# A change to a kernel

A Trainium2 kernel in raw Bass. Each change is traced through the code before it is run; then its result is given, and at the end why.

## The inputs

From the reference program:

~~~python
D_MODEL = 1024
BATCH = 1
SEQ = 512
DEPTH = 1
CHUNK = 64
Q_BLOCK = 128
DA_HEADS = 4
DA_HEAD_DIM = 64
DA_WIDTH = DA_HEADS * 2 * DA_HEAD_DIM
SB_HEADS = 8
SB_HEAD_DIM = 64
SB_WIDTH = SB_HEADS * SB_HEAD_DIM
MIX_WIDTH = DA_WIDTH + SB_WIDTH
IN_WIDTH = 3 * DA_WIDTH + 3 * SB_WIDTH
REL_BUCKETS = 32
REL_MAX_DIST = 128
N_GROUPS = 4
EXPERTS_PER_GROUP = 8
N_EXPERTS = N_GROUPS * EXPERTS_PER_GROUP
TOP_K = 2
EXPERT_HIDDEN = 512
MOE_BLOCK = 256
EPS = 1e-6
CTX_LEN = 256
GRID_W = 64
FOURIER_GROUPS = 4
FOURIER_GROUP_DIM = 128
FOURIER_WIDTH = FOURIER_GROUPS * FOURIER_GROUP_DIM
MLA_HEADS = 8
QK_NOPE_DIM = 64
QK_ROPE_DIM = 32
V_HEAD_DIM = 64
Q_LORA_RANK = 256
KV_LORA_RANK = 128
MIX_WIDTH_2 = FOURIER_WIDTH + MLA_HEADS * V_HEAD_DIM
KV_COL = FOURIER_WIDTH + Q_LORA_RANK
IN_WIDTH_2 = FOURIER_WIDTH + Q_LORA_RANK + KV_LORA_RANK + QK_ROPE_DIM
D_FF = -(-8 * D_MODEL // (3 * 256)) * 256
ROPE_BASE = 10000.0
NORM_EPS = 1e-6
_drawn_inputs = setup_inputs
def setup_inputs(seed=0):
    out = dict(first_inputs(seed))
    for name, value in second_inputs(seed + 1).items():
        if name != "x":
            out[name + "_2"] = value
    return out
def setup_inputs(seed=0):
    import zlib
    import numpy as np
    out = dict(_drawn_inputs(seed))
    spreads = {}
    factors = {'qn_g': 2.677,
     'kn_g': 3.153,
     'lam_q1': 62.068,
     'sb_out_g': 2.824,
     'b_router_g': 53.608,
     'b_router_e': 6.544,
     'ctx_2': 3.155,
     'g_q_a_2': 8.0,
     'g_kv_a_2': 2.978,
     'lam_k2': 2.77,
     'subln_g': 4.071,
     'g_ffn': 2.86,
     'b_ada_2': 3.83,
     'g_post_mix_2': 4.877,
     'g_pre_ffn_2': 3.261,
     'g_post_ffn_2': 4.54}
    for name, (base, spread) in spreads.items():
        noise = np.random.default_rng([zlib.crc32(name.encode()), seed]).standard_normal(out[name].shape)
        drawn = base * np.exp(spread * noise) if base else spread * noise
        out[name] = __import__('jax').numpy.asarray(drawn.astype(out[name].dtype))
    for name, factor in factors.items():
        out[name] = (out[name] * factor).astype(out[name].dtype)
    return out
~~~

## The kernel

This version passes the check below. Parts that the changes do not touch are left out, as marked.

~~~python
from contextlib import ExitStack
import numpy as np
import concourse.bass as bass
from concourse import mybir
F32 = mybir.dt.float32
F32R = mybir.dt.float32r
SBUF_BYTES = 229376
I32 = mybir.dt.int32
ALU = mybir.AluOpType
ACT = mybir.ActivationFunctionType
AX = mybir.AxisListType.X
EPS = 1e-6
NSLOT = 5
SLOT = 4096
# ... lines 15 to 20 left out
N_PARAM = 927
C_ID, C_BLK, C_ONE, C_NTRI, C_NONE, C_STRI, C_REV, C_IOTA, C_IE, C_THR, C_PERM, C_I99, C_THH, C_FOLD, C_END = (
    0, 128, 256, 384, 512, 640, 768, 896, 1024, 1056, 1064, 1192, 1200, 1208, 1272)
class Steps:
    def __init__(self, e, sem):
        self.e, self.sem, self.n = e, sem, 0
    def __call__(self, ins):
        self.n += 1
        ins.then_inc(self.sem, 1)
        self.e.wait_ge(self.sem, self.n)
def bc(a, n):
    return a.unsqueeze(len(a.shape)).to_broadcast(list(a.shape) + [n])
def mid(a, n):
    return a.unsqueeze(1).to_broadcast([a.shape[0], n, a.shape[1]])
# ... lines 35 to 46 left out
def program(nc, I, out):
    ctx = ExitStack()
    with ctx:
        body(nc, ctx, I, out)
def body(nc, ctx, I, out):
    base, end = {}, [-(-(SBUF_BYTES - nc.sbuf_bytes_remaining) // 32) * 32]
    def sb(name, shape, dt=F32):
        base[name] = end[0]
        end[0] += -(-4 * int(np.prod(shape[1:])) // 32) * 32
        assert end[0] <= SBUF_BYTES
        return nc.alloc_sbuf_tensor_at(name, shape, dt, offset=base[name])
    def again(name, shape, on, at=0):
        return nc.alloc_sbuf_tensor_at(name, shape, F32R, offset=base[on] + 4 * at)
    def sem(name):
        return ctx.enter_context(nc.semaphore(name))
    ring = sb("ring", [128, NSLOT, SLOT])
# ... lines 63 to 65 left out
    B2, B3 = B23[:, 0:4096], B23[:, 4096:12288]
# ... lines 67 to 69 left out
    PRM = sb("PRM", [128, N_PARAM + 320])
# ... lines 71 to 91 left out
    def prm(n):
        at[0] += n
        assert at[0] <= N_PARAM + 320
        return PRM[:, at[0] - n:at[0]]
# ... lines 96 to 123 left out
    brs = B3[0:4, 6144:6784]
    HH, HL = (again(n, [128, 8, 512], o) for n, o in (("HH", "B23"), ("HL", "TO")))
    dq, dk, sq, sk = (B3[:, 2048 * m:2048 * m + 2048].rearrange("p (m n) -> p m n", m=4) for m in range(4))
    dv = B1[:, 0:2048].rearrange("p (t n) -> p t n", t=4)
    sv = B1[:, 2048:4096].rearrange("p (t n) -> p t n", t=4)
    QX = ring[:, 4, :].rearrange("p (s m n) -> p s m n", s=2, m=4)
    dq1, sq1 = QX[:, 0], QX[:, 1]
    UH, UL = ([again(f"{n}{k}", [128, 1024], "ring", SLOT * 3 + 2048 * k + a) for k in range(2)] for n, a in (("UH", 0), ("UL", 1024)))
# ... lines 132 to 137 left out
    AD = [B2[:, 2048 + 512 * g:2560 + 512 * g] for g in range(3)]
# ... lines 139 to 141 left out
    oT = B2.rearrange("p (c n) -> p c n", c=8)
    LP = [TMP[:, 1280 * k:1280 * k + 1280] for k in range(2)]
    AE = [TMP[:, 2560:3840], B2[:, 0:1280], ring[:, 3, 2560:3840]]
    LH = [again("LH0", [128, 1280], "ring", SLOT * 3), again("LH1", [128, 1280], "B1")]
    LL = [again("LL0", [128, 1280], "ring", SLOT * 3 + 1280), again("LL1", [128, 1280], "TO", 512)]
    TRI = again("TRI", [128, 256], "ring", SLOT * 3 + 3840)
# ... lines 148 to 156 left out
    h2T = B3[:, 0:4096].rearrange("p (c n) -> p c n", c=8)
    LT = TMP[:, 3584:4096]
    OH = [B2[:, 512 * k:512 * k + 512].rearrange("p (t n) -> p t n", t=4) for k in range(2)]
    OHX = B2[:, 1024:1536].rearrange("p (t n) -> p t n", t=4)
    XT = [B2[:, 1536 + 1024 * k:2560 + 1024 * k].rearrange("p (c n) -> p c n", c=8) for k in range(2)]
    SL = TMP[0:64, 0:512]
    HG = [TMP[0:64, 512 + 512 * k:1024 + 512 * k] for k in range(2)]
    HT = [TMP[:, 1536 + 256 * k:1792 + 256 * k].rearrange("p (f n) -> p f n", f=4) for k in range(2)]
    YS = [TMP[:, 2048 + 512 * k:2560 + 512 * k] for k in range(2)]
    hcT = TO[:, 0:2048].rearrange("p (c n) -> p c n", c=8)
    crows = TO[:, 2048:4096].rearrange("p (t n) -> p t n", t=2)
    SI = SMI[:, 0:8].rearrange("p (j t) -> p j t", j=2)
    itf = small[:, 56:57]
    dat = [0]
    def tmp(*shape):
        n = int(np.prod(shape))
        w = TMP[:, dat[0]:dat[0] + n]
        dat[0] += n
        assert dat[0] <= 3584
        if len(shape) == 2:
            return w.rearrange("p (a b) -> p a b", a=shape[0])
        if len(shape) == 3:
            return w.rearrange("p (a b c) -> p a b c", a=shape[0], b=shape[1])
        return w
    L, L2 = tmp(4, 36), tmp(4, 36)
# ... lines 182 to 189 stand in the diff
    TX = TMP[:, 2048:2304].rearrange("p (f n) -> p f n", f=4)
    cell = small[0:1, 57:59]
    cmpx = small[0:1, 0:32]
    basex = small[:, 60:61]
    icell = SMI[0:1, 9:11]
    GB = [B3[:, 1024 * k:1024 * k + 1024] for k in range(8)]
    jc = TMP[:, 0:1024]
    hT = B1[:, :].rearrange("p (c n) -> p c n", c=8)
    DR = [B2[:, 128 * k:128 * k + 128] for k in range(4)]
    FT, FC = B3[:, 0:4096].rearrange("p (t n) -> p t n", t=4), B3[:, 4096:4352]
    Vv = B3[:, 4352:7424].rearrange("p (t n) -> p t n", t=6)
    KV = B3[:, 7424:7936]
    catT = B2.rearrange("p (c n) -> p c n", c=8)
    RC, RSn = TMP[:, 3072:3584], TMP[:, 3584:4096]
    qa = TO[:, 0:1024].rearrange("p (m n) -> p m n", m=2)
    QSQ, qden = [TMP[:, 0:512], TMP[:, 512:1024]], TMP[:, 0:512]
    QB = [ring[0:96, 3, 512 * h:512 * h + 512] for h in range(8)]
    KB = [ring[0:96, 4, 768 * h:768 * h + 768] for h in range(5)] + [TO[0:96, 1024 + 768 * h:1792 + 768 * h] for h in range(3)]
    KR = KB[0][64:96, :]
    KVc = ring[:, 4, 3840:4096]
    kraw_c, kraw = TO[:, 3328:3584], TO[:, 3584:4096]
    RT = LW[:, 0:512]
    xr, ur = TMP[:, 0:512], TMP[:, 512:1024]
    gpm = TO[:, 0:1024]
    gpf = TMP[:, 3072:4096]
    DG = [B2[:, 2048 + 512 * n:2560 + 512 * n] for n in range(4)]
    UT = [TMP[:, 0:512], TMP[:, 2048:2560]]
    AG, FS = TMP[:, 512:1536].rearrange("p (t n) -> p t n", t=4), TMP[:, 1536:2048]
    PT = [B[:, 0:3072].rearrange("p (k n) -> p k n", k=6) for B in (B1, B3)]
    E2 = [TMP[:, 768 * k:768 * k + 768] for k in range(3)]
    sc = 96.0 ** -0.5
    yt = TMP[:, 1024:2048]
    XH, XL = (again(n, [128, 8, 512], "ring", SLOT * k) for n, k in (("XH", 3), ("XL", 4)))
    WH = [again(f"WH{k}", [128, 2048], o, 0) for k, o in enumerate(("B1", "TO"))]
    WL = [again(f"WL{k}", [128, 2048], o, 2048) for k, o in enumerate(("B1", "TO"))]
    xn3 = B3[:, 4096:8192].rearrange("p (t n) -> p t n", t=4)
# ... lines 226 to 263 stand in the diff
        line_up = {I_EXP + 1: [3, 4], I_EXP + 5: [NSLOT + 2, NSLOT + 1, NSLOT]}.get(i, []) + line_up
        if i == I_IN2:
            line_up = [k for k in line_up if k < 3]
        if i == I_EXP + 57:
            line_up.remove(NSLOT + 2)
        k = line_up.pop(0)
# ... lines 270 to 276 stand in the diff
        k = where[i]
        return ring[:, k, lo:hi] if k < NSLOT else (B3[:, 0:4096], B3[:, 4096:8192], TO)[k - NSLOT][:, lo:hi]
    def slot(i, n, cols, at=0):
        return slot_at(i, at, at + n * cols).rearrange("p (c n) -> p c n", c=n)
    i1, iw, i0 = I_IN2, I_IN2 + 1, I_IN2 + 2
    W1, W0 = slot(i1, 8, 416), slot(i0, 8, 512)
    WQ = slot(iw, 2, 768)
    WKV = slot_at(iw, 1536, 2560)
    WF = slot(iw, 4, 128, 2560)
    wv = WKV[:, 512:1024]
    WO2 = [slot(I_OUT + h, 8, 512) for h in range(2)]
    slot_in = [sem(f"slot{k}_in") for k in range(NSLOT + 3)]
    x_in = [sem(f"x{t}_in") for t in range(4)]
    prm_in, cst_in, ohb_in, brow_out, tbr_in, zero_out = (
        sem(n) for n in ("prm_in", "cst_in", "ohb_in", "brow_out", "tbr_in", "zero_out"))
    eps_set, zero_set, x_rstd, xn_act, xn_dve, qg_set, brow_mm, brow_cp = (
        sem(n) for n in ("eps_set", "zero_set", "x_rstd", "xn_act", "xn_dve", "qg_set", "brow_mm", "brow_cp"))
    xT_mm, hT_hi, hT_lo, proj_hi, proj_lo, proj_mm = (
        sem(n) for n in ("xT_mm", "hT_hi", "hT_lo", "proj_hi", "proj_lo", "proj_mm"))
    dn_act, dn_mm, dqk_out, dv_out, sq_out, sk_out, sv_out = (
        sem(n) for n in ("dn_act", "dn_mm", "dqk_out", "dv_out", "sq_out", "sk_out", "sv_out"))
    tb_mm, tb_cp, lam_dot, lam_exp, lam_set, cs_exp, cs_set = (
        sem(n) for n in ("tb_mm", "tb_cp", "lam_dot", "lam_exp", "lam_set", "cs_exp", "cs_set"))
    da_s, da_max, da_exp, da_w, da_T, da_wt, da_o, od_out = (
        sem(n) for n in ("da_s", "da_max", "da_exp", "da_w", "da_T", "da_wt", "da_o", "od_out"))
    ada_mm, ada_row, ada_T, ada_mod, mod_set = (sem(n) for n in ("ada_mm", "ada_row", "ada_T", "ada_mod", "mod_set"))
    tri_set, sb_z, sb_log, sb_relu, sb_lsel, sb_split, sb_s, sb_exp, sb_asel, sb_o, sb_oT = (
        sem(n) for n in ("tri_set", "sb_z", "sb_log", "sb_relu", "sb_lsel", "sb_split", "sb_s", "sb_exp", "sb_asel", "sb_o", "sb_oT"))
    sbn_act, sbn_mm, sbn_out, od_sq, od_rs, od_nrm, od_T, od_hi, od_lo, so_hi, so_lo = (
        sem(n) for n in ("sbn_act", "sbn_mm", "sbn_out", "od_sq", "od_rs", "od_nrm", "od_T", "od_hi", "od_lo", "so_hi", "so_lo"))
    wo_hi, wo_lo, wo_mm, x1 = (sem(n) for n in ("wo_hi", "wo_lo", "wo_mm", "x1"))
    h2_sq, h2_rs, h2_T, h2c_act, h2c_dve, h2n, lg_mm, lg_cp, lg_T, rt_step, ms_set, rank_mm, s0_set = (
        sem(n) for n in ("h2_sq", "h2_rs", "h2_T", "h2c_act", "h2c_dve", "h2n", "lg_mm", "lg_cp", "lg_T", "rt_step", "ms_set", "rank_mm", "s0_set"))
    eg_sub, e2_sub, eg_exp, gate_set, si_set = (sem(n) for n in ("eg_sub", "e2_sub", "eg_exp", "gate_set", "si_set"))
# ... lines 311 to 316 stand in the diff
        sem(n) for n in ("go_dve", "go_pe", "go_act", "ov_dve", "ov_pe", "ov_act", "ov_w1", "ov_w3", "ov_w2", "ov_y", "ov_step", "ov_done"))
    spent = x_in + [prm_in, cst_in, ohb_in, brow_out, tbr_in, zero_out, eps_set, x_rstd, xn_act, xn_dve, qg_set, brow_mm, brow_cp,
                    xT_mm, hT_hi, hT_lo, proj_hi, proj_lo, proj_mm, dn_act, dn_mm, dqk_out, dv_out, sq_out, sk_out, sv_out,
                    tb_mm, tb_cp, lam_dot, lam_exp, lam_set, cs_exp, cs_set, da_s, da_max, da_exp, da_w, da_T, da_wt, da_o, od_out,
                    ada_mm, ada_row, ada_T, ada_mod, tri_set, sb_z, sb_log, sb_relu, sb_lsel, sb_split, sb_s, sb_exp,
                    sb_asel, sb_oT, sbn_act, sbn_mm, sbn_out, od_sq, od_rs, od_nrm, od_T, od_hi, od_lo, so_hi, so_lo, wo_hi, x1,
                    sb_o, wo_lo, wo_mm, h2_sq, h2_rs, h2_T, h2c_act, h2c_dve, lg_mm, lg_cp, lg_T]
    again_ = iter(spent)
    gb_in = [next(again_) for n in range(8)]
    ft_in, rope_in, out_done = (next(again_) for n in ("ft_in", "rope_in", "out_done"))
    xo, xo_act, xo_T, hT_dve, hT_act = (next(again_) for n in ("xo", "xo_act", "xo_T", "hT_dve", "hT_act"))
    qa_mm, qa_act, qa_dve, qn_mm, kv_mm, kr_act, kvn_act, kvn_mm, kvn_dve = (
        next(again_) for n in ("qa_mm", "qa_act", "qa_dve", "qn_mm", "kv_mm", "kr_act", "kvn_act", "kvn_mm", "kvn_dve"))
    qr_mm, q_dve, q_act, kr_mm, kr_dve, pos_mm, pos_act, pos_dve, tu_mm, tu_dve = (
        next(again_) for n in ("qr_mm", "q_dve", "q_act", "kr_mm", "kr_dve", "pos_mm", "pos_act", "pos_dve", "tu_mm", "tu_dve"))
    v_mm, v_act, k_mm, k_dve, k_act, kr_pool = (next(again_) for n in ("v_mm", "v_act", "k_mm", "k_dve", "k_act", "kr_pool"))
    dg_set, sp_mm, sp_cp, fi_mm, fi_cp, fc_mm, fc_cp, ft_mm, ft_cp, fo_mm, fo_cp = (
        next(again_) for n in ("dg_set", "sp_mm", "sp_cp", "fi_mm", "fi_cp", "fc_mm", "fc_cp", "ft_mm", "ft_cp", "fo_mm", "fo_cp"))
# ... lines 335 to 340 left out
    def consumed(j):
# ... lines 342 to 345 left out
        if j < I_EXP:
            return wo_lo, 4 * (j - I_WO) + 4
        if j < I_IN2:
            return (dn_mm2 if (j - I_EXP) % 3 == 2 else up_mm), (j - I_EXP) // 3 + 1
        if j == i1:
            return kv_mm, 2
        if j < I_OUT:
            return fo_mm, 4
        if j < I_GU:
            return wout_mm, 8
        if j < I_DN:
            return ws_lo, 2 * (j - I_GU) + 2
        return ws_lo, 22 + 2 * (j - I_DN) + 2
    def passes(step):
        def go(e):
            n = e.alloc_register("passes")
            e.reg_load(n, SMI[0:1, 8:9])
            with e.If_ne(n, 0):
                with e.Fori(0, e.snap(n, min_val=1, max_val=NOVF)):
                    step(e)
        return go
    def sp_pass(e):
        for s in (go_dve, go_pe, go_act):
            e.sem_inc(s, 1)
# ... lines 370 to 378 stand in the diff
        e.wait_ge(ov_y, 32)
        for s in (ov_dve, ov_pe, ov_act, ov_w1, ov_w3, ov_w2, ov_y):
# ... lines 381 to 388 stand in the diff
            load(i)
        e.wait_ge(brow_cp, 2)
        e.dma_start(bdram, brs).then_inc(brow_out, 16)
        e.wait_ge(brow_out, 16)
        e.wait_ge(xn_act, 2)
        e.wait_ge(xn_dve, 2)
        for h in range(4):
            e.dma_start(TBR[h], bass.AP(tensor=bdram.tensor, offset=640 * h, ap=[[1, 128], [1, 512]])).then_inc(tbr_in, 16)
        for i in range(3, I_EXP + 1):
            e.wait_ge(*consumed(before[i]))
            load(i)
        e.wait_ge(sb_o, 4)
        load(I_EXP + 1)
        load(I_EXP + 2)
        for i in range(I_EXP + 3, I_EXP + 5):
            e.wait_ge(*consumed(before[i]))
            load(i)
        e.wait_ge(wo_mm, 32)
        load(I_EXP + 5)
        load(I_EXP + 6)
        e.wait_ge(lg_mm, 1)
        load(I_EXP + 7)
        for i in range(I_EXP + 8, i0):
# ... lines 412 to 423 stand in the diff
        passes(sp_pass)(e)
        e.nop().then_inc(ov_done, 1)
        e.wait_ge(xo, 8)
        load(i0)
        e.dma_start(FT, I["FT"].rearrange("(t p) n -> p t n", p=128)).then_inc(ft_in, 16)
        e.dma_start(FC, I["FC"]).then_inc(ft_in, 16)
        e.dma_start(TMP[:, 3072:4096], I["ROPE"]).then_inc(rope_in, 16)
        for i in range(I_OUT, len(items)):
            e.wait_ge(*consumed(before[i]))
            load(i)
        for k in range(4):
            for c, n in ((slice(0, 1024), 2),) if k < 3 else ((slice(0, 512), 2), (slice(512, 1024), 4)):
                e.wait_ge(gf_dve, 2 * k + n)
                e.dma_start(out[0, 128 * k:128 * k + 128, c], X[:, k, c]).then_inc(out_done, 16)
        e.wait_ge(out_done, 16 * 5)
    def gpsimd(e):
        for z in (dq[64:128], dq1[0:64], sq[64:128], sq1[0:64]):
            e.memset(z, 0.0).then_inc(zero_set, 1)
# ... lines 442 to 456 left out
        for k in range(4):
            for j in range(2):
                e.indirect_dma_start(out=GB[2 * k + j], out_offset=None, in_=ydram,
                                     in_offset=bass.IndirectOffsetOnAxis(ap=SI[:, j, k:k + 1], axis=0)).then_inc(gb_in[2 * k + j], 16)
# ... lines 461 to 465 left out
    def pe_pass(e):
        e.wait_ge(go_pe, 1)
        e.sem_clear(go_pe)
# ... lines 469 to 473 left out
        e.wait_ge(ov_w1, 16)
        e.wait_ge(ov_w3, 16)
        for c in range(8):
            for r, w in ((64, WX1), (0, WX3)):
# ... lines 478 to 484 left out
        e.wait_ge(ov_w2, 16)
        for f in range(4):
            for h in range(2):
                m = mm(e, P[6][64 * h:64 * h + 64, :], TX[:, f, :], WX2[:, f, 512 * h:512 * h + 512], f == 0, f == 3)
        m.then_inc(ov_pe, 1)
    def tensor(e):
# ... lines 491 to 547 left out
        for i in range(18):
# ... lines 549 to 568 left out
            if i < 12:
# ... lines 570 to 574 left out
                e.wait_ge(slot_in[where[I_ADA + i]], landed[I_ADA + i])
                w = slot(I_ADA + i, 8, 512)
# ... lines 577 to 730 left out
        for x in range(NE + 1):
            if x < NE:
                if x == NE - 1:
                    turn(x - 1)
                i = I_EXP + 3 * x
                w1, w3, b = slot(i, 8, 512), slot(i + 1, 8, 512), 2 + x % 2
# ... lines 737 to 740 left out
                e.wait_ge(slot_in[where[i]], landed[i])
                e.wait_ge(slot_in[where[i + 1]], landed[i + 1])
                for c in range(8):
                    xt = XT[x // 2 % 2][:, c, 64 * (x % 2):64 * (x % 2) + 64]
                    mm(e, P[b][64:128, :], xt, w1[:, c, :], c == 0, c == 7)
                    m = mm(e, P[b][0:64, :], xt, w3[:, c, :], c == 0, c == 7)
                m.then_inc(up_mm, 1)
            if x in (25, 26):
                ctx_cols(4 * (x - 25))
            if x >= 1:
                y = x - 1
                if x != NE - 1:
                    turn(y)
                i, b = I_EXP + 3 * y + 2, 6 + y % 2
                w2 = slot(i, 4, 1024)
                if y >= 2:
                    e.wait_ge(ys_cp, y - 1)
                e.wait_ge(slot_in[where[i]], landed[i])
                e.wait_ge(ht_cp, y + 1)
                for f in range(4):
                    for h in range(2):
                        m = mm(e, P[b][64 * h:64 * h + 64, :], HT[y % 2][:, f, :], w2[:, f, 512 * h:512 * h + 512], f == 0, f == 3)
                m.then_inc(dn_mm2, 1)
            if x in (25, 26):
                ctx_cols(4 * (x - 25) + 2)
            if x % 2 == 1 and x + 1 < NE:
                gather(x // 2 + 1)
        def small_keys(b, src, n):
# ... lines 769 to 774 stand in the diff
        small_keys(1, hcT, 256).then_inc(cx_mm, 1)
        e.wait_ge(cx_act, 1)
        mm(e, P[2][:, 0:256], ones, LW[:, 0:256], True, True).then_inc(cx_mm, 1)
        e.wait_ge(cx_dve, 1)
        mm(e, P[1][64:96, 0:256], fold, kraw_c, True, True).then_inc(cx_mm, 1)
        e.wait_ge(slot_in[where[iw]], landed[iw])
        e.wait_ge(cx_dve, 2)
        for m in range(4):
            mm(e, P[3 + m][:, 0:256], WKV[:, 128 * m:128 * m + 128], KVc, True, True).then_inc(cx_mm, 1)
        e.wait_ge(cx_dve, 7)
        e.wait_ge(cx_act, 7)
        e.wait_ge(si_set, 1)
        passes(pe_pass)(e)
        for k in range(4):
            e.wait_ge(xo_act, 4 * k + 4)
            for h in range(2):
                for q in range(4):
                    m = mm(e, P[2 * k + h][:, 128 * q:128 * q + 128], X[:, k, 512 * h + 128 * q:512 * h + 128 * q + 128], DR[k], True, True)
                m.then_inc(xo_T, 1)
# ... lines 794 to 815 left out
        def values(k, b):
            src = KVc[:, 128 * k:128 * k + 128] if k < 2 else KV[:, 128 * k - 256:128 * k - 128]
            mm(e, P[b], src, wv, True, True).then_inc(v_mm, 1)
# ... lines 819 to 864 left out
        e.wait_ge(slot_in[where[i0]], landed[i0])
# ... lines 866 to 937 left out
        for i in range(35):
# ... lines 939 to 965 left out
            if i in (32, 33):
                h = i - 32
                e.wait_ge(slot_in[where[I_OUT + h]], landed[I_OUT + h])
# ... lines 969 to 1042 left out
    def act_pass(e):
        e.wait_ge(go_act, 1)
        e.sem_clear(go_act)
# ... lines 1046 to 1049 left out
    def scalar(e):
# ... lines 1051 to 1053 left out
        def ln(dst, src, n):
            return e.activation(dst, src, ACT.Ln, scale=1.0 / n, bias=epsc[0:src.shape[0], :])
        def rsqrt(dst):
            return e.activation(dst, dst, ACT.Exp, scale=-0.5)
        e.dma_start(PRM[:, 0:N_PARAM], I["PRM"]).then_inc(prm_in, 16)
        e.dma_start(CST[:, :], I["CST"]).then_inc(cst_in, 16)
        e.dma_start(OHB, I["OHB"]).then_inc(ohb_in, 16)
# ... lines 1061 to 1072 left out
        def proj_high(n):
            w, u = slot(n // 4, 8, 512), n % 4
            src = w[:, 2 * u:2 * u + 2, :] if n // 4 in (2, 5) else w[:, :, 128 * u:128 * u + 128]
            if u == 0:
                e.wait_ge(slot_in[where[n // 4]], landed[n // 4])
            if n >= 2:
                e.wait_ge(proj_mm, n - 1)
            e.activation(UH[n % 2][:, :].rearrange("p (c n) -> p c n", c=src.shape[1]), src, ACT.Copy).then_inc(proj_hi, 1)
# ... lines 1081 to 1145 left out
        def wo_high(n):
            h, u = n // 4, n % 4
            if u == 0:
                e.wait_ge(slot_in[where[I_WO + h]], landed[I_WO + h])
# ... lines 1150 to 1155 left out
            e.activation(VH[n % 2][:, :].rearrange("p (c n) -> p c n", c=2), slot(I_WO + h, 8, 512)[:, 2 * u:2 * u + 2, :],
# ... lines 1157 to 1221 left out
        for x in range(NE + 1):
            if x == 24:
                ln_exp_table()
                e.wait_ge(ctx_in, 16)
                for k in range(2):
                    e.activation(TMP[:, 3072:4096], crows[:, k, :], ACT.Square, accum_out=sso[:, k:k + 1]).then_inc(cr_act, 1)
                    e.wait_ge(cr_act, k + 1)
                ln(rso[:, 0:2], sso[:, 0:2], 1024).then_inc(cr_act, 1)
                e.wait_ge(cr_act, 3)
                rsqrt(rso[:, 0:2]).then_inc(cr_act, 1)
            if x < NE:
                if x:
                    e.wait_ge(up_hg, x)
                e.wait_ge(up_mm, x + 1)
                e.activation(SL, P[2 + x % 2][64:128, :], ACT.Silu).then_inc(up_sl, 1)
            if x >= 1:
                y = x - 1
                if y >= 2:
                    e.wait_ge(y_out[y % 2], 32 * (y // 2))
                e.wait_ge(dn_mm2, y + 1)
                e.activation(YS[y % 2], P[6 + y % 2], ACT.Copy).then_inc(ys_cp, 1)
                e.wait_ge(ys_cp, y + 1)
# ... lines 1244 to 1249 stand in the diff
        ln(LW[:, 256:512], P[2][:, 0:256], 128).then_inc(cx_act, 1)
        e.wait_ge(cx_act, 2)
        rsqrt(LW[:, 256:512]).then_inc(cx_act, 1)
        for m in range(4):
            e.wait_ge(cx_mm, 5 + m)
            e.activation(KB[2 * m + 1][0:64, 0:256], P[3 + m][64:128, 0:256], ACT.Copy).then_inc(cx_act, 1)
        for k in range(2):
            e.wait_ge(y_out[k], NE * 16)
        e.wait_ge(cx_dve, 7)
        passes(act_pass)(e)
        def turned_rows(k):
            e.wait_ge(xo_T, 2 * k + 2)
            for c in range(4, 8):
                e.activation(hT[:, c, 128 * k:128 * k + 128], P[2 * k + 1][:, 128 * c - 512:128 * c - 384], ACT.Identity,
                             scale=Am[:, c, 0:1], bias=MOD[:, c, 0:1]).then_inc(hT_act, 1)
        ln_exp_table()
        e.wait_ge(ov_done, 1)
        for k in range(4):
            e.wait_ge(xo, 2 * k + 2)
# ... lines 1269 to 1333 left out
                h, qt = y // 4, y % 4
                if y == 0:
                    e.wait_ge(fi_mm, 4)
                    e.wait_ge(ft_mm, 4)
                if y >= 8 and y % 8 == 0:
                    e.wait_ge(ml_o, y // 8)
                e.wait_ge(ml_T, y + 1)
                e.activation(PT[h % 2][:, :, 128 * qt:128 * qt + 128], psf[:, 2048:2816].rearrange("p (c n) -> p c n", c=6),
                             ACT.Copy).then_inc(ml_pt, 1)
            if i < 32:
                k, p = i % 3, 2 * (i % 2)
                if i == 0:
                    e.wait_ge(fo_mm, 4)
                if i >= 3:
                    e.wait_ge(ml_T, i - 2)
                e.wait_ge(ml_max, 2 * i + 2)
                e.activation(E2[k], psf[:, 512 * p:512 * p + 768], ACT.Exp, bias=nm[:, k:k + 1], scale=sc,
                             accum_out=zz[:, k:k + 1]).then_inc(ml_e, 1)
# ... lines 1352 to 1358 stand in the diff
            if n % 2 == 0:
                e.wait_ge(slot_in[where[i]], landed[i])
            if n == 0:
                e.wait_ge(ml_o, 4)
            elif n == 1:
                e.wait_ge(gm_dve, 8)
            elif n < 24:
                e.wait_ge(gu_mm, 2 * n)
            else:
                e.wait_ge(down_mm, 8 * (n - 23))
            e.activation(WH[n % 2][:, :].rearrange("p (c n) -> p c n", c=src.shape[1]), src, ACT.Copy).then_inc(ws_hi, 1)
        def modulated_half(s):
            r = slice(256 * s, 256 * s + 256)
            for c in range(9):
                if c in (2, 3, 6, 7):
                    if s or c >= 4:
                        e.wait_ge(h3_lo, 8 * s + c - 3)
                    e.wait_ge(h3_T, 8 * s + (c | 1) + 1)
# ... lines 1377 to 1426 left out
    def v_pass(e):
        e.wait_ge(go_dve, 1)
        e.sem_clear(go_dve)
# ... lines 1430 to 1446 left out
        e.sem_clear(ov_step)
    def vector(e):
        def minus(dst, src, high):
            return e.tensor_tensor(dst, src, high, ALU.subtract)
        def times(dst, src, s, other, op1):
            return e.scalar_tensor_tensor(out=dst, in0=src, scalar=s, in1=other, op0=ALU.mult, op1=op1)
# ... lines 1453 to 1461 left out
        def proj_low(n):
            w, u = slot(n // 4, 8, 512), n % 4
            src = w[:, 2 * u:2 * u + 2, :] if n // 4 in (2, 5) else w[:, :, 128 * u:128 * u + 128]
            hi, lo = (x[n % 2][:, :].rearrange("p (c n) -> p c n", c=src.shape[1]) for x in (UH, UL))
            e.wait_ge(proj_hi, n + 1)
            minus(lo, src, hi).then_inc(proj_lo, 1)
# ... lines 1468 to 1559 left out
        def wo_low(n):
# ... lines 1561 to 1563 left out
            minus(lo, slot(I_WO + h, 8, 512)[:, 2 * u:2 * u + 2, :], hi).then_inc(wo_lo, 1)
# ... lines 1565 to 1665 left out
        def gather(p):
# ... lines 1667 to 1676 left out
            if p >= 2:
                e.wait_ge(up_mm, 2 * p - 2)
# ... lines 1679 to 1730 left out
        def ctx_cols(c):
            e.wait_ge(cT_mm, c // 2 + 1)
            for d in range(2):
                e.tensor_scalar(hcT[:, c + d, :], P[5][:, 256 * d:256 * d + 256], Am[:, c + d, 1:2], MOD[:, c + d, 1:2],
                                ALU.mult, ALU.add).then_inc(cT_dve, 1)
        for x in range(NE + 1):
            if x == 24:
                e.wait_ge(cr_act, 4)
                for k in range(2):
                    e.tensor_scalar(crows[:, k, :], crows[:, k, :], rso[:, k:k + 1], None, ALU.mult).then_inc(cr_dve, 1)
            if x == NE - 1:
                hidden_cols(x - 1)
            if x < NE:
                hidden(x)
            if x in (25, 26):
                ctx_cols(4 * (x - 25))
            if x >= 1 and x != NE - 1:
                hidden_cols(x - 1)
            if x in (25, 26):
# ... lines 1750 to 1755 stand in the diff
        times(KVc, P[0][:, 0:256], kvg, LW[:, 256:512], ALU.mult).then_inc(cx_dve, 1)
        e.wait_ge(cx_mm, 4)
        e.tensor_copy(KR[:, 0:256], P[1][64:96, 0:256]).then_inc(cx_dve, 1)
        for m in range(4):
            e.wait_ge(cx_mm, 5 + m)
            e.tensor_copy(KB[2 * m][0:64, 0:256], P[3 + m][0:64, 0:256]).then_inc(cx_dve, 1)
        for k in range(2):
            e.wait_ge(y_out[k], NE * 16)
        e.wait_ge(cx_act, 7)
        passes(v_pass)(e)
        def turned_rows(k):
            e.wait_ge(xo_T, 2 * k + 1)
            for c in range(4):
                e.tensor_scalar(hT[:, c, 128 * k:128 * k + 128], P[2 * k][:, 128 * c:128 * c + 128], Am[:, c, 0:1], MOD[:, c, 0:1],
                                ALU.mult, ALU.add).then_inc(hT_dve, 1)
        e.wait_ge(h2n, 4)
        for k in range(4):
            for j in range(2):
                if j:
# ... lines 1775 to 1837 left out
            e.wait_ge(ml_max, 2 * i + 1)
            e.tensor_scalar(nm[:, k:k + 1], mx[:, k:k + 1], -sc, None, ALU.mult).then_inc(ml_max, 1)
        row_max(0)
        row_max(1)
        e.wait_ge(fo_mm, 4)
        e.tensor_copy(catT[:, 3, :], P[5]).then_inc(fo_cp, 1)
        for i in range(35):
            if 2 <= i < 32:
                row_max(i)
            if i >= 10 and i % 8 == 2:
                m = i // 8 - 1
                e.wait_ge(ml_o, m + 1)
                e.tensor_copy(catT[:, 4 + m, :], P[6 + m % 2]).then_inc(ml_cat, 1)
            if 1 <= i < 33:
                y, k = i - 1, (i - 1) % 3
                e.wait_ge(ml_e, y + 1)
                e.reciprocal(rz[:, k:k + 1], zz[:, k:k + 1]).then_inc(ml_n, 1)
                e.wait_ge(ml_n, 2 * y + 1)
# ... lines 1856 to 1862 stand in the diff
            e.wait_ge(ws_hi, n + 1)
            minus(lo, src, hi).then_inc(ws_lo, 1)
        def modulated_half(s):
            r = slice(256 * s, 256 * s + 256)
            for c in range(9):
                if c in (0, 1, 4, 5):
                    if s or c >= 4:
                        e.wait_ge(h3_lo, 8 * s + c - 3)
                    e.wait_ge(h3_T, 8 * s + (c | 1) + 1)
                    b = (0, 2)[s] + c // 2
                    e.tensor_scalar(HF[c % 4], P[b][:, 256 * (c % 2):256 * (c % 2) + 256], Af[:, c:c + 1], MOD[:, 24 + c:25 + c, 0],
                                    ALU.mult, ALU.add).then_inc(h3_dve, 1)
                if c:
                    d = c - 1
                    e.wait_ge(h3_hi, 8 * s + c)
                    minus(XL[:, d, r], HF[d % 4], XH[:, d, r]).then_inc(h3_lo, 1)
        def gained(k, gp, c, done, n):
            times(yt[:, c], psf[:, 1024 * k:1024 * k + 1024][:, c], rs[:, k:k + 1], gp[:, c], ALU.mult).then_inc(done, 1)
# ... lines 1881 to 1923 left out
def constants():
    f = np.float32
    c = np.zeros((128, C_END), f)
    p = np.arange(128)
    c[:, C_ID:C_ID + 128] = np.eye(128)
# ... lines 1929 to 1933 left out
    c[:, C_REV:C_REV + 128] = np.eye(128)[::-1]
    c[:, C_IOTA:C_IOTA + 128] = p[None, :]
    c[:, C_IE:C_IE + 32] = np.arange(32)[None, :]
    c[:, C_THR:C_THR + 7] = CAP * np.arange(1, 8)[None, :]
    c[:, C_THH:C_THH + 7] = CAP * np.arange(1, 8)[None, :] - 0.5
    c[:, C_I99:C_I99 + 8] = np.arange(8)[None, :] - 99
    for i in range(128):
        h = (i // 8) % 2
        c[i + 8 if h == 0 else i - 8, C_PERM + i] = -1 if h == 0 else 1
    c[:, C_FOLD:C_FOLD + 32] = np.tile(np.eye(32), (4, 1))
    c[:, C_FOLD + 32:C_FOLD + 64] = np.tile(c[0:32, C_PERM:C_PERM + 32], (4, 1))
    rel = np.arange(640) - 511
    n = np.abs(rel)
    nf = np.maximum(n, 1).astype(f)
    large = 8 + (np.log(nf / f(8)) / f(np.log(16.0)) * f(8)).astype(np.int32)
    bucket = np.where(rel > 0, 16, 0) + np.where(n < 8, n, np.minimum(large, 15))
    ohb = (np.arange(32)[:, None] == bucket[None, :]).astype(f)
    a = 2 * np.pi * np.outer(p, p) / 128
    fc = np.concatenate([np.cos(a), np.sin(a)], 1).astype(f)
    q = np.arange(512)
    a = 2 * np.pi * (np.outer(q, q) % 512) / 512
    ft = (np.concatenate([np.cos(a), -np.sin(a)], 1) / 256).astype(f)
    inv = f(10000.0) ** (-np.arange(8, dtype=f) / f(8))
    rope = np.zeros((32, 1024), f)
    for i in range(32):
        pos = (q // 64 if i < 16 else q % 64).astype(f)
# ... lines 1960 to 1967 stand in the diff
    def twice(v):
        return np.concatenate([v.reshape(-1), v.reshape(-1)])[:, None]
    def every(*vs):
        v = np.concatenate([v.reshape(-1) for v in vs])
        return np.broadcast_to(v[None, :], (128, v.size))
    rb = np.zeros((128, 4), a["rel_bias"].dtype)
    rb[0:32] = a["rel_bias"]
    wr = np.zeros((1024, 64), a["w_router_g"].dtype)
    wr[:, 0:4], wr[:, 4:36] = a["w_router_g"][0], a["w_router_e"][0]
    return np.ascontiguousarray(np.concatenate([
        cols(a["g_attn"]), cols(a["g_ffn"]), cols(a["g_pre_mix_2"]), cols(a["g_pre_ffn_2"]), cols(a["g_post_mix_2"]),
        cols(a["g_post_ffn_2"]), twice(a["qn_g"]), twice(a["kn_g"]), twice(a["sb_out_g"]), cols(a["subln_g"]),
        cols(a["g_kv_a_2"]), cols(a["g_q_a_2"]), cols(a["b_ada_2"]),
# ... lines 1981 to 1989 stand in the diff
    nc = _bacc.Bacc("TRN2", target_bir_lowering=False, num_devices=1)
# ... lines 1991 to 1999 stand in the diff
    out = nc.dram_tensor("out_0", (1, 512, 1024), F32, kind="ExternalOutput").ap()
    program(nc, I, out)
    r = _run(nc, [arrays], core_ids=[0])
    return r.results[0]["out_0"]
~~~

## The check

Each version is built for the chip and then run in the instruction-level simulator with its race detector on. The run must end, and the outputs must be finite and agree with the reference within bounds. A version can fail by a data race, a semaphore race, a deadlock, NaN or inf, wrong values, a read of memory that it has not written, or a refusal by the build. The simulator fills memory that was never written with NaN and refuses most reads of bytes that still belong to an earlier tile. The race detector takes semaphore waits and drains, with what follows from them, as order. Queue order serves between TensorE's matmuls and transposes, except in the row-tile case below; on another engine it does not order a compute instruction's write after an earlier compute instruction's read, whatever the distance. It also counts as data races, when nothing orders them, two engines on one PSUM bank and 32-partition quadrant, reads included; two matmuls from different row tiles of one tiling mode into one bank and quadrant; and two Pool instructions in which different Q7 cores both read or both write the same 16 partitions, the cores being counted from each operand's start partition. A wait on an engine's compute instruction covers its earlier compute instructions. Most reads of SBUF or PSUM bytes last written under another tensor's name are refused, padding included.

## Change 1, to the kernel above

~~~diff
--- before.py
+++ after.py
@@ -182,8 +182,9 @@
     lg = L[:, :, 0:4]
     MM, MS = tmp(2, 4, 32), tmp(4, 32)
     eg, zg, pgs, e2, dn_ = tmp(4, 4), tmp(4), tmp(4), tmp(4), tmp(4)
-    WX1, WX3 = (B[:, 0:4096].rearrange("p (c n) -> p c n", c=8) for B in (B3, B2))
-    WX2 = ring[:, 3, :].rearrange("p (c n) -> p c n", c=4)
+    WX = [B3[:, 0:4096], B2, ring[:, 3, :]]
+    WX1, WX3 = (w.rearrange("p (c n) -> p c n", c=8) for w in WX[0:2])
+    WX2 = WX[2].rearrange("p (c n) -> p c n", c=4)
     OX = [TMP[:, 256 * j:256 * j + 256].rearrange("p (t n) -> p t n", t=4) for j in range(2)]
     XX = TMP[:, 512:1024].rearrange("p (c n) -> p c n", c=8)
     SX, HX, YX = TMP[0:64, 1024:1536], TMP[0:64, 1536:2048], TMP[:, 2304:2816]
@@ -226,38 +227,22 @@
     HF = [TMP[:, 2048 + 256 * k:2304 + 256 * k] for k in range(4)]
     aT = B23[:, 0:11264].rearrange("p (f n) -> p f n", f=22)
     SG = [TMP[:, 2048 + 512 * k:2560 + 512 * k] for k in range(2)]
-    def kview(w, c0, c1):
-        return w[:, c0:c1].rearrange("(c p) n -> p c n", p=128)
-    items = []
-    for m in range(6):
-        items.append([(0, 8, 512, kview(I["w_in"][0], 512 * m, 512 * m + 512))])
+    items = [I["w_in"][m] for m in range(6)]
     I_ADA = len(items)
-    for b in range(12):
-        items.append([(0, 8, 512, kview(I["w_ada_2"][0], 512 * b, 512 * b + 512))])
+    items += [I["w_ada_2"][b] for b in range(12)]
     I_WO = len(items)
-    for h in range(2):
-        items.append([(0, 8, 512, kview(I["w_o"][0], 512 * h, 512 * h + 512))])
+    items += [I["w_o"][h] for h in range(2)]
     I_EXP = len(items)
     for x in range(NE):
-        items.append([(0, 8, 512, kview(I["w1"][0, x], 0, 512))])
-        items.append([(0, 8, 512, kview(I["w3"][0, x], 0, 512))])
-        items.append([(0, 4, 1024, kview(I["w2"][0, x], 0, 1024))])
+        items += [I["w1"][x], I["w3"][x], I["w2"][x]]
     I_IN2 = len(items)
-    items.append([(0, 8, 416, kview(I["w_in_2"][0], 512, 928))])
-    items.append([(0, 2, 768, kview(I["w_q_b_2"][0], 0, 768)), (1536, 1, 1024, kview(I["w_kv_b_2"][0], 0, 1024)),
-                  (2560, 4, 128, I["w_fourier_2"][0].rearrange("g c d -> c g d"))])
-    items.append([(0, 8, 512, kview(I["w_in_2"][0], 0, 512))])
+    items += [I["w_in_2"][:, 0:3328], I["w_b_2"], I["w_in_2"][:, 3328:7424]]
     I_OUT = len(items)
-    for h in range(2):
-        items.append([(0, 8, 512, kview(I["w_out_2"][0], 512 * h, 512 * h + 512))])
+    items += [I["w_out_2"][h] for h in range(2)]
     I_GU = len(items)
-    for b in range(11):
-        items.append([(0, 8, 256, kview(I["w_gate_2"][0], 256 * b, 256 * b + 256)),
-                      (2048, 8, 256, kview(I["w_up_2"][0], 256 * b, 256 * b + 256))])
+    items += [I["w_gu_2"][b] for b in range(11)]
     I_DN = len(items)
-    for b in range(6):
-        n = min(4, 22 - 4 * b)
-        items.append([(0, n, 1024, kview(I["w_down_2"][0][512 * b:512 * b + 128 * n, :], 0, 1024))])
+    items += [I["w_down_2"][:, 4096 * b:min(4096 * b + 4096, 22528)] for b in range(6)]
     where, before, landed = [], [], []
     line_up, count = [0, 1, 2], [0] * (NSLOT + 3)
     for i in range(len(items)):
@@ -270,7 +255,7 @@
         line_up.append(k)
         before.append(max([j for j in range(i) if where[j] == k], default=None))
         where.append(k)
-        count[k] += 16 * len(items[i])
+        count[k] += 16
         landed.append(count[k])
     last_in_TO = max(j for j in range(len(items)) if where[j] == NSLOT + 2)
     def slot_at(i, lo, hi):
@@ -311,6 +296,7 @@
     oh_set, ga_mm, ga_xt, up_mm, up_sl, up_hg, hg_T, ht_cp, dn_mm2, ys_cp = (
         sem(n) for n in ("oh_set", "ga_mm", "ga_xt", "up_mm", "up_sl", "up_hg", "hg_T", "ht_cp", "down_mm", "ys_cp"))
     y_out = [sem("y0_out"), sem("y1_out")]
+    cleared = sem("cleared")
     ctx_in, cr_act, cr_dve, cT_mm, cT_dve = (sem(n) for n in ("ctx_in", "cr_act", "cr_dve", "cT_mm", "cT_dve"))
     cx_mm, cx_act, cx_dve = (sem(n) for n in ("cx_mm", "cx_act", "cx_dve"))
     go_dve, go_pe, go_act, ov_dve, ov_pe, ov_act, ov_w1, ov_w3, ov_w2, ov_y, ov_step, ov_done = (
@@ -370,9 +356,9 @@
         e.wait_ge(ov_dve, 1)
         x = e.value_load(icell[:, 0:1], min_val=0, max_val=NE - 1)
         y = e.value_load(icell[:, 1:2], min_val=NE * CAP, max_val=(NTILE - 1) * CAP)
-        e.dma_start(WX1, I["w1"][0, bass.ds(x, 1)].rearrange("e (c p) n -> p (e c) n", p=128)).then_inc(ov_w1, 16)
-        e.dma_start(WX3, I["w3"][0, bass.ds(x, 1)].rearrange("e (c p) n -> p (e c) n", p=128)).then_inc(ov_w3, 16)
-        e.dma_start(WX2, I["w2"][0, bass.ds(x, 1)].rearrange("e (c p) n -> p (e c) n", p=128)).then_inc(ov_w2, 16)
+        e.dma_start(WX[0], I["w1"][bass.ds(x, 1)].rearrange("e p n -> p (e n)")).then_inc(ov_w1, 16)
+        e.dma_start(WX[1], I["w3"][bass.ds(x, 1)].rearrange("e p n -> p (e n)")).then_inc(ov_w3, 16)
+        e.dma_start(WX[2], I["w2"][bass.ds(x, 1)].rearrange("e p n -> p (e n)")).then_inc(ov_w2, 16)
         e.wait_ge(ov_act, 2)
         for h in range(2):
             e.dma_start(ydram[bass.ds(y, CAP), 512 * h:512 * h + 512], YX[64 * h:64 * h + 64, :]).then_inc(ov_y, 16)
@@ -381,8 +367,7 @@
             e.sem_clear(s)
     def sync(e):
         def load(i):
-            for at_, n, cols, src in items[i]:
-                e.dma_start(slot(i, n, cols, at_), src).then_inc(slot_in[where[i]], 16)
+            e.dma_start(slot_at(i, 0, items[i].shape[1]), items[i]).then_inc(slot_in[where[i]], 16)
         for t in range(4):
             e.dma_start(X[:, t, :], I["x"][0, 128 * t:128 * t + 128, :]).then_inc(x_in[t], 16)
         for i in range(3):
@@ -412,12 +397,12 @@
             if i == I_EXP + 72:
                 e.wait_ge(*consumed(last_in_TO))
                 e.dma_start(crows, I["ctx_2"][0].rearrange("(t p) n -> p t n", p=128)).then_inc(ctx_in, 16)
-            if i == I_EXP + 48:
-                e.wait_ge(up_mm, 12)
-                for s in spent:
-                    e.sem_clear(s)
             e.wait_ge(*consumed(before[i]))
             load(i)
+        e.wait_ge(up_mm, 12)
+        for s in spent:
+            e.sem_clear(s)
+        e.nop().then_inc(cleared, 1)
         for k in range(2):
             e.wait_ge(y_out[k], NE * 16)
         e.wait_ge(si_set, 1)
@@ -769,6 +754,7 @@
             for c in range(8):
                 m = mm(e, P[b][32 * (c % 4):32 * (c % 4) + 32, 0:n], W1[:, c, 384:416], src[:, c, :], c < 4, c >= 4)
             return m
+        e.wait_ge(cleared, 1)
         e.wait_ge(slot_in[where[i1]], landed[i1])
         e.wait_ge(cT_dve, 8)
         acc(e, P[0][:, 0:256], [(W1[:, c, 256:384], hcT[:, c, :]) for c in range(8)]).then_inc(cx_mm, 1)
@@ -1244,6 +1230,7 @@
                 for h in range(2):
                     e.dma_start(ydram[CAP * y:CAP * y + CAP, 512 * h:512 * h + 512], YS[y % 2][64 * h:64 * h + 64, :]).then_inc(y_out[y % 2], 16)
         ln_exp_table()
+        e.wait_ge(cleared, 1)
         e.wait_ge(cx_mm, 1)
         e.activation(LW[:, 0:256], P[0][:, 0:256], ACT.Square).then_inc(cx_act, 1)
         e.wait_ge(cx_mm, 3)
@@ -1352,7 +1339,7 @@
         def ffn_high(n):
             if n < 22:
                 i = I_GU + n // 2
-                src = slot(i, 16, 256)[:, :, 128 * (n % 2):128 * (n % 2) + 128]
+                src = slot(i, 16, 128, 2048 * (n % 2))
             else:
                 i = I_DN + (n - 22) // 2
                 src = slot(i, 2, 1024, 2048 * (n % 2))
@@ -1750,6 +1737,7 @@
                 ctx_cols(4 * (x - 25) + 2)
             if x % 2 == 1 and x + 1 < NE:
                 gather(x // 2 + 1)
+        e.wait_ge(cleared, 1)
         e.wait_ge(cx_mm, 2)
         e.tensor_copy(kraw_c, P[1][:, 0:256]).then_inc(cx_dve, 1)
         e.wait_ge(cx_act, 3)
@@ -1856,7 +1844,7 @@
                 e.tensor_scalar(E2[k], E2[k], rz[:, k:k + 1], None, ALU.mult).then_inc(ml_n, 1)
         def ffn_low(n):
             if n < 22:
-                src = slot(I_GU + n // 2, 16, 256)[:, :, 128 * (n % 2):128 * (n % 2) + 128]
+                src = slot(I_GU + n // 2, 16, 128, 2048 * (n % 2))
             else:
                 src = slot(I_DN + (n - 22) // 2, 2, 1024, 2048 * (n % 2))
             hi, lo = (w[n % 2][:, :].rearrange("p (c n) -> p c n", c=src.shape[1]) for w in (WH, WL))
@@ -1960,8 +1948,7 @@
         ang = pos * inv[i % 8]
         rope[i, 0:512], rope[i, 512:1024] = np.cos(ang), np.sin(ang)
     return {"CST": c, "OHB": ohb, "FC": fc, "FT": ft, "ROPE": np.tile(rope, (4, 1))}
-_INS = ["x", "w_in", "w_o", "w1", "w3", "w2", "ctx_2", "w_ada_2", "w_in_2", "w_q_b_2", "w_kv_b_2", "w_fourier_2", "w_out_2",
-        "w_gate_2", "w_up_2", "w_down_2"]
+_INS = ["x", "ctx_2"]
 def packed(a):
     def cols(v):
         return v.reshape(-1, 128).T
@@ -1981,9 +1968,26 @@
         np.stack([cols(a["c_2"]), cols(a["c_ctx_2"])], axis=2).reshape(128, 16),
         every(a["lam_q1"], a["lam_k1"], a["lam_q2"], a["lam_k2"]), every(a["b_router_g"], a["b_router_e"]),
         wr.reshape(8, 128, 64).transpose(1, 0, 2).reshape(128, 512), rb], axis=1))
-def parted(a, w):
-    h = a.reshape(a.shape[0], a.shape[1], 8, -1)
-    return np.ascontiguousarray(np.concatenate([h[..., :w].reshape(*a.shape[:2], -1), h[..., w:].reshape(*a.shape[:2], -1)], axis=2))
+def tiles(w, n):
+    k, m = w.shape
+    return np.ascontiguousarray(w.reshape(k // 128, 128, m // n, n).transpose(2, 1, 0, 3).reshape(m // n, 128, k // 128 * n))
+def parted(w, n):
+    h = w.reshape(w.shape[0], 8, -1)
+    return np.concatenate([h[..., :n].reshape(w.shape[0], -1), h[..., n:].reshape(w.shape[0], -1)], axis=1)
+def weights(a):
+    gu = np.concatenate([tiles(a[n][0], 128)[:, :, None] for n in ("w_gate_2", "w_up_2")], axis=2)
+    w_in_2, w_f = a["w_in_2"][0], a["w_fourier_2"][0]
+    return {
+        "w_in": tiles(a["w_in"][0], 512), "w_ada_2": tiles(a["w_ada_2"][0], 512), "w_o": tiles(a["w_o"][0], 512),
+        "w1": np.concatenate([tiles(w, 512) for w in a["w1"][0]]), "w3": np.concatenate([tiles(w, 512) for w in a["w3"][0]]),
+        "w2": np.concatenate([tiles(w, 1024) for w in a["w2"][0]]),
+        "w_in_2": np.concatenate([tiles(w_in_2[:, 512:928], 416)[0], tiles(w_in_2[:, 0:512], 512)[0]], axis=1),
+        "w_b_2": np.concatenate([tiles(parted(a["w_q_b_2"][0], 64), 768)[0], tiles(parted(a["w_kv_b_2"][0], 64), 1024)[0],
+                                 w_f.transpose(1, 0, 2).reshape(128, 512)], axis=1),
+        "w_out_2": tiles(a["w_out_2"][0], 512),
+        "w_gu_2": np.ascontiguousarray(gu.reshape(11, 2, 128, 2048).transpose(0, 2, 1, 3).reshape(11, 128, 4096)),
+        "w_down_2": tiles(a["w_down_2"][0], 1024)[0],
+    }
 def kernel(**inputs):
     import concourse.bacc as _bacc
     from concourse.bass_utils import run_bass_kernel_spmd as _run
@@ -1991,9 +1995,9 @@
     arrays, I = {}, {}
     given = {n: np.ascontiguousarray(inputs[n]) for n in _INS}
     given.update(constants())
-    for n, w in (("w_q_b_2", 64), ("w_kv_b_2", 64)):
-        given[n] = parted(given[n], w)
-    given["PRM"] = packed({n: np.asarray(a) for n, a in inputs.items()})
+    host = {n: np.asarray(a) for n, a in inputs.items()}
+    given.update(weights(host))
+    given["PRM"] = packed(host)
     for n, a in given.items():
         arrays[f"in_{n}"] = a
         I[n] = nc.dram_tensor(f"in_{n}", a.shape, mybir.dt.from_np(a.dtype), kind="ExternalInput").ap()
~~~

### Trace

1. The hunks, in order.
 - WX: B3[:, 0:4096], B2 and ring slot 3 are kept as flat [128, 4096] operands, and WX1, WX3, WX2 become views of them.
 - items: each item becomes one DRAM access pattern [128, n] in place of a list of pieces.
 - count: each load adds 16, whatever the item.
 - `cleared`: one new semaphore.
 - sp_pass: three loads through a register-held expert index.
 - load(): one DMA per item.
 - sync: the clear of `spent` moves from i == I_EXP + 48 to after the loading loop, followed by a nop that increments `cleared`.
 - tensor, scalar, vector: each gains `e.wait_ge(cleared, 1)`.
 - ffn_high and ffn_low: the source becomes slot(i, 16, 128, 2048 * (n % 2)).
 - Host: _INS shrinks; tiles, parted and weights build the DRAM layouts.

2. Does `tiles` give the old placement? w_in is [1024, 3072]. reshape(8, 128, 6, 512).transpose(2, 1, 0, 3) gives [m, p, c, n] and then (6, 128, 4096). Element (m, p, 512c + n) is row 128c + p, column 512m + n. The removed kview has "(c p) n -> p c n" over the same columns, which matches. w_ada_2 with 6144 columns gives 12 tiles, and w_o gives 2. For the experts, tiles(w, 512) is (1, 128, 4096), concatenated to (32, 128, 4096). w2, [512, 1024], gives 4 rows of 1024 per partition, also 4096, as `slot(i, 4, 1024)` reads it.

3. The mixed items. w_in_2: columns 512:928 give 8 * 416 = 3328 and columns 0:512 give 4096, together 7424. The items slice 0:3328 and 3328:7424, and are read by `W1, W0 = slot(i1, 8, 416), slot(i0, 8, 512)`. Order and widths agree.
 w_b_2: w_q_b is [256, 768], which `parted` turns into 512 + 256 columns; the tile is 2 * 768 = 1536. w_kv_b is [128, 1024], 1024 more, ending at 2560. Fourier adds 512, ending at 3072. WQ starts at 0, WKV at 1536, WF at 2560. The removed code parted the same two weights at 64, and "g c d -> c g d" equals transpose(1, 0, 2). These agree.

4. The gate/up layout. D_FF = 2816. tiles(gate, 128) is (22, 128, 1024); with up on axis 2 it is (22, 128, 2, 1024). reshape(11, 2, 128, 2048).transpose(0, 2, 1, 3) gives, per block b and partition, u = 0, 1 with 2048 values each: 8 gate chunks of 128, then 8 up chunks of 128.
 For n = 0, slot(I_GU, 16, 128, 0) reads columns 0:2048; for n = 1, 2048:4096; for n = 21, block 10, the second half. Chunk c < 8 is gate columns 128n to 128n + 127 and c ≥ 8 is up, just what the old `[:, :, 128 * (n % 2):...]` of a (16, 256) view gave. The shape stays [128, 16, 128], so the WH and WL views keep c = 16. ffn_high and ffn_low change alike.
 w_down_2 is (128, 22528). b = 0 takes 0:4096; b = 5 takes 20480:22528, 2048 wide. n = 32 reads block 5 at offset 0, 2048 wide, so nothing past the loaded bytes is read.

5. Do load counts and waits agree? load(i) starts one DMA with `.then_inc(slot_in[where[i]], 16)`, and count adds 16. iw formerly had three pieces and GU items two; both sides fall to one. The destination slot_at(i, 0, shape[1]) is 2-D, [128, n], as is the source, all fp32 with 128 partitions. The largest run is 4096 * 4 = 16 KiB, and 128 rows over 16 engines are far under the descriptor limit. Each reload still waits for consumed(before[i]). This closes.

6. The pass loads. `I["w1"][bass.ds(x, 1)].rearrange("e p n -> p (e n)")`: the source is (1, 128, 4096) with steps 524288, 4096, 1. The result is [128, 4096], equal to WX[0]. x is bounded by NE - 1 = 31, so it is inside the tensor.
 Can e and n merge? The old "(e c)" merge had matching strides (8 * 65536 = 524288). The new one does not match, since 4096 * 1 is not 524288, but e has count 1 and its step is never taken. Mathematically the merge is exact. Whether the builder drops a unit dimension is not printed, so a refusal stays a small risk and not a finding.
 The consumers read WX1, WX3, WX2 under the same tensors and waits ov_w1, ov_w3, ov_w2. Each value still reaches 16 from one DMA.

7. The moved clear: can it come before a last wait on a spent semaphore? It still follows `e.wait_ge(up_mm, 12)` and now all loads before i0 as well, so whatever ordered the old users before it still does.
 Can a new life of a spent semaphore begin before the clear? In the old place, loads after the clear carried the order through slot_in. Now i1 and iw are loaded before the clear, so that chain is gone; `cleared` must replace it.

8. Reuse engine by engine. PE: from the expert loop to its wait it increments up_mm, dn_mm2, cT_mm and their like, none of them in `spent`. After its wait come cx_mm, fresh, then xo_T and later names. ACT: cr_act, up_sl, ys_cp and y_out are fresh names; cx_act and xo_act come after the wait. DVE: cr_dve, cT_dve, oh_set and ht_cp are fresh; xo and hT_dve come after `cleared`. Sync: ft_in and rope_in are used after the clear in its own program.
 Pool: gb_in gathers ydram into GB, which lies in B3, the pass's WX1 area. Its guarding lines are left out (442 to 456). ov_done is issued after the clear on sync, so a Pool wait on it carries the order; that wait is not shown.

9. Does the nop signal the clear? The Trainium skill's PSUM page warns that a nop increment does not signal completion of engine instructions, but calls semaphore operations sequencer instructions, a separate class. Here the preceding work is sem_clear on the sync sequencer, with no engine instruction or DMA whose completion `cleared` is meant to carry. Slot data retain their own slot_in waits. `e.nop().then_inc(ov_done, 1)` remains a separate later signal.

10. Is there a cycle? Before `cleared`, sync waits on up_mm and dn_mm2 values of the expert loop, at most 32, and on the consumption of the last TO item. PE reaches its `cleared` wait only after x = NE, when all these increments are issued. ACT and DVE wait after their own loops, so PE's ht_cp and ys_cp waits are served. The ctx load at I_EXP + 72 precedes `cleared` and serves cr_act at x = 24. i0 is loaded after `xo` 8, outside the loop. No cycle.

11. Semaphore space: the printed allocations sum to about 136 with `cleared`, against 256 in hardware; lines 335 to 340 and the reserved number are not printed. One more is a slight risk. Host names: x and ctx_2 stay in _INS; the weights, constants and PRM cover every printed I[...] use. The old w_q_b_2, w_kv_b_2 and w_fourier_2 have no printed reader left.

12. Weighing: the layouts reproduce the old bytes, counts match on both sides, and the three new waits restore the clear order on PE, ACT and DVE. The riskiest new access is the dynamic expert load with its unit-dimension merge; its shape and bounds close it apart from builder behaviour. Second is the moved clear, closed by `e.wait_ge(cleared, 1)` ahead of each reuse, with Pool resting on unseen lines. The forecast is a pass.

Verdict before the run: it passes the check (chance of passing: 80 in 100).

### Result

The version passed the check. It also gave the right result on a Trainium2 chip.

## Why change 1 passed

A near version failed with a semaphore race:

~~~text
SemaphoreRace: DVE (I-3535) waits for semaphore $108 x0_in >= 16 but is not ordered after SP (I-332) (cleared it to 0), which can make it false again: on hardware the wait may pass before that, after it, or never.
~~~

From that version to this one:

~~~diff
--- before.py
+++ after.py
@@ -297,4 +297,5 @@
         sem(n) for n in ("oh_set", "ga_mm", "ga_xt", "up_mm", "up_sl", "up_hg", "hg_T", "ht_cp", "down_mm", "ys_cp"))
     y_out = [sem("y0_out"), sem("y1_out")]
+    cleared = sem("cleared")
     ctx_in, cr_act, cr_dve, cT_mm, cT_dve = (sem(n) for n in ("ctx_in", "cr_act", "cr_dve", "cT_mm", "cT_dve"))
     cx_mm, cx_act, cx_dve = (sem(n) for n in ("cx_mm", "cx_act", "cx_dve"))
@@ -402,4 +403,5 @@
         for s in spent:
             e.sem_clear(s)
+        e.nop().then_inc(cleared, 1)
         for k in range(2):
             e.wait_ge(y_out[k], NE * 16)
@@ -753,4 +755,5 @@
                 m = mm(e, P[b][32 * (c % 4):32 * (c % 4) + 32, 0:n], W1[:, c, 384:416], src[:, c, :], c < 4, c >= 4)
             return m
+        e.wait_ge(cleared, 1)
         e.wait_ge(slot_in[where[i1]], landed[i1])
         e.wait_ge(cT_dve, 8)
@@ -1228,4 +1231,5 @@
                     e.dma_start(ydram[CAP * y:CAP * y + CAP, 512 * h:512 * h + 512], YS[y % 2][64 * h:64 * h + 64, :]).then_inc(y_out[y % 2], 16)
         ln_exp_table()
+        e.wait_ge(cleared, 1)
         e.wait_ge(cx_mm, 1)
         e.activation(LW[:, 0:256], P[0][:, 0:256], ACT.Square).then_inc(cx_act, 1)
@@ -1734,4 +1738,5 @@
             if x % 2 == 1 and x + 1 < NE:
                 gather(x // 2 + 1)
+        e.wait_ge(cleared, 1)
         e.wait_ge(cx_mm, 2)
         e.tensor_copy(kraw_c, P[1][:, 0:256]).then_inc(cx_dve, 1)
~~~

`spent` begins with `x_in`, and `gb_in` takes the first eight names of `again_`, so `gb_in[0]` is x0_in. The semaphore holds 16 from its first life, the load of X. SP must clear it before the vector engine waits on it again for the gathered rows, or that wait can pass on the old 16.

Formerly the clear stood at `if i == I_EXP + 48`, ahead of further `load(i)` calls. A later slot_in wait therefore carried the order on to the other engines. Now the clear follows the whole loop, i1 and iw included, so none of those loads stands behind it.

The near version lacks `cleared`. Its message names exactly this: DVE waits for x0_in >= 16, not ordered after SP's clear. That the wait is the one on `gb_in[0]` is likely, since its line is left out.

In this version SP issues `e.nop().then_inc(cleared, 1)` after the clears, and the vector engine's `e.wait_ge(cleared, 1)` precedes `e.wait_ge(cx_mm, 2)` and all that follows. The tensor and scalar engines have the same wait ahead of their reused names. The rule, that a wait of the new life must be ordered after a clear that could make it false again, comes from the message. Pool has no printed wait on `cleared`; its guard is left out.

The trace in hindsight. The forecast was right. Step 7 decided it, with "that chain is gone; `cleared` must replace it", and step 8 followed the order engine by engine. One sentence of step 5 is too wide by the printed code: "Each reload still waits for consumed(before[i])" does not hold for i0, which takes one of slots 0 to 2 again and is loaded after `e.wait_ge(xo, 8)` instead, as step 10 says. Step 8 left out the wait the near run names: its vector list gives xo and hT_dve but not `gb_in[0]`, which is x0_in; the same `cleared` wait covers it. The recount of step 11 gives 136. The result settles the unit-dimension merge in step 6, the semaphore space in step 11 and the nop in step 9: build, simulator and chip all accepted them in this run. Step 8's Pool part rested on left-out lines, so which line guards it remains unseen.

To carry over. When a block of semaphore clears is moved behind the loads that used to carry its order to other engines, list each reused name by its alias in the old life and check that every other engine that waits on it or increments it first waits on something issued after the clear.
